# A change to a kernel

A Trainium2 kernel in raw Bass. Each change is traced through the code before it is run; then its result is given, and at the end why.

## The inputs

From the reference program:

~~~python
D_MODEL = 1024
BATCH = 1
SEQ = 512
DEPTH = 1
HEAD_DIM = 64
A_HEADS = 8
A_Q_RANK = 256
A_V_LATENT = 128
IDX_HEADS = 8
IDX_DIM = 64
B_HEADS = 8
D_FF = 2816
MAX_TOPK = 256
Q_BLOCK = 128
ROPE_THETA = 10000.0
EPS = 1e-6
A_WIDTH = A_HEADS * HEAD_DIM
B_WIDTH = B_HEADS * HEAD_DIM
IN_SPLITS = (A_Q_RANK, HEAD_DIM, A_V_LATENT, IDX_DIM, IDX_HEADS,
             B_WIDTH, B_WIDTH, B_WIDTH, D_MODEL, D_MODEL)
IN_COLS = sum(IN_SPLITS)
CHUNK = 64
D_MIX = D_MODEL
M_HEADS = 4
M_WIDTH = D_MIX // 2
M_HEAD_DIM = M_WIDTH // M_HEADS
CONV_WIDTH = 4
A_HEADS_2 = 4
A_WIDTH_2 = D_MIX - M_WIDTH
A_HEAD_DIM = A_WIDTH_2 // A_HEADS_2
A_QK_DIM = A_HEAD_DIM // 2
IN_SIZES = (2 * M_WIDTH, M_WIDTH, M_WIDTH, M_HEADS, M_HEADS, A_WIDTH_2, A_WIDTH_2, A_WIDTH_2)
IN_COLS_2 = sum(IN_SIZES)
IN_SPLITS_2 = tuple(int(s) for s in np.cumsum(IN_SIZES)[:-1])
N_GROUPS = 4
EXPERTS_PER_GROUP = 8
N_EXPERTS = N_GROUPS * EXPERTS_PER_GROUP
TOP_K = 2
D_EXPERT = D_MODEL // 2
def setup_inputs(seed=0):
    out = dict(first_inputs(seed))
    for name, value in second_inputs(seed + 1).items():
        if name != "x":
            out[name + "_2"] = value
    return out
def setup_inputs(seed=0):
    import zlib
    import numpy as np
    out = dict(_drawn_inputs(seed))
    spreads = {}
    factors = {'g_cq': 3.033,
     'g_q_a': 5.344,
     'g_k_a': 6.546,
     'g_ffn2': 3.176,
     'norm1_w_2': 2.833,
     'b_igate_2': 64.0,
     'conv_b_2': 37.592,
     'm_norm_w_2': 40.44,
     'q_norm_w_2': 5.538,
     'k_norm_w_2': 5.764,
     'lambda_k1_2': 64.0,
     'a_norm_w_2': 33.112,
     'b_group_2': 29.056,
     'b_expert_2': 39.336,
     'norm2_w_2': 8.0}
    for name, (base, spread) in spreads.items():
        noise = np.random.default_rng([zlib.crc32(name.encode()), seed]).standard_normal(out[name].shape)
        drawn = base * np.exp(spread * noise) if base else spread * noise
        out[name] = __import__('jax').numpy.asarray(drawn.astype(out[name].dtype))
    for name, factor in factors.items():
        out[name] = (out[name] * factor).astype(out[name].dtype)
    return out
~~~

## The kernel

This version passes the check below. Parts that the changes do not touch are left out, as marked.

~~~python
import collections
import contextlib
import functools
import itertools
import numpy as np
import concourse.bass as bass
from concourse import mybir
F32 = mybir.dt.float32
F32R = mybir.dt.float32r
I32 = mybir.dt.int32
ALU = mybir.AluOpType
ACT = mybir.ActivationFunctionType
# ... lines 13 to 19 left out
NB = 32
BLK = 64
NX = 15
NBIG = 10
BIG = 8192
COLS = {}
def _cols():
    at = 0
# ... lines 28 to 73 left out
        self.t, self.before, self.at = t, before, at
class Ring:
    def __init__(self, tiles):
        self.slots = collections.deque([t, None, n] for n, t in enumerate(tiles))
    def take(self, until):
        t, before, at = self.slots.popleft()
# ... lines 80 to 87 left out
        before, self.until[n] = self.until[n], until
# ... lines 89 to 91 left out
class Counts:
# ... lines 93 to 95 left out
        self.sems, self.n, self.at, self.real, self.engine = {}, {}, {}, False, None
# ... lines 97 to 100 left out
    def did(self, stream, *key, by=1):
        name = stream if by == 16 else self.OWN.get(stream, self.engine)
        n = self.n[name] = self.n.get(name, 0) + by
        if not self.real:
            assert (stream,) + key not in self.at, (stream, key)
            self.at[(stream,) + key] = name, n
        assert self.at[(stream,) + key] == (name, n)
        return self.sem(name), by
    def after(self, stream, *key):
        if not self.real:
            return None, 1
        name, n = self.at[(stream,) + key]
        return self.sem(name), n
class Nothing:
    def then_inc(self, sem, by):
        return self
# ... lines 117 to 119 left out
    def wait_ge(self, sem, value):
        if self.e is not None and self.passed.get(id(sem), 0) < value:
            self.passed[id(sem)] = value
            self.e.wait_ge(sem, value)
# ... lines 124 to 131 left out
    def tensor_tensor(self, *a, **k):
        return self.e.tensor_tensor(*a, **k) if self.e is not None else Nothing()
# ... lines 134 to 151 left out
    def dma_start(self, *a, **k):
        return self.e.dma_start(*a, **k) if self.e is not None else Nothing()
# ... lines 154 to 159 left out
def build(nc, A, out):
    with contextlib.ExitStack() as ctx:
        counts = Counts(nc, ctx)
        did, after = counts.did, counts.after
# ... lines 164 to 172 left out
        def pair(shape, name="t"):
# ... lines 174 to 213 left out
        units = []
        ahead = [AHEAD]
        def unit(parts, k, n, until, whole=False, raw=None):
# ... lines 217 to 229 left out
        def dense(steps, key, parts, K, act, until, ready=None, n=None, raw=None):
# ... lines 231 to 270 left out
        def ffn(gate, up, down, gain, nxt):
# ... lines 272 to 275 left out
            for half in range(2):
                for m in range(11):
                    c0, key = (half * 11 + m) * 128, (gain, half, m)
                    first = half == m == 0
# ... lines 280 to 316 left out
        REG = [(0, 0, 0), (1, 0, 512), (2, 0, 1024), (1, 384, 896)]
        PARTS = ((0, 0, 512), (1, 512, 512), (2, 1024, 256))
        def mixer1():
# ... lines 320 to 443 left out
            def turn_p(p):
                i, _, hh = jobs[2 * p]
# ... lines 446 to 448 left out
            def expand(grp):
                i, g, _ = jobs[4 * grp]
# ... lines 451 to 719 left out
            for m in range(8):
                b = dense(steps, ("wo", m), wcols("w_out", m * 128, 128), 8, mg, ("x", "mix1", m))
                if m == 0:
                    first = steps.pop()
                    continue
                if m == 1:
                    second = steps.pop()
# ... lines 727 to 732 left out
        def mixer2():
# ... lines 734 to 752 left out
            M.raw, cv = sb([128, 515], F32, "raw"), ring(2, [128, 512], "cv")
            M.mq, M.mk = [pair([128, 512], "mq") for _ in range(2)], [pair([128, 512], "mk") for _ in range(2)]
            sos, M.em = ring(2, [128, 512], "so"), sb([128, 512], F32, "em")
            M.sel = sb([128, 4], F32R, "sel")
            assert place[0] <= top_end
# ... lines 758 to 760 left out
            def conv_in(m):
                s = Step("conv_in", m=m, bank=convs[m], y=cv.take(("conv", m)), before=prev[0])
# ... lines 763 to 943 left out
            M.aq.append(pair([128, 512], "aq"))
            M.ak.append(pair([128, 512], "ak"))
            p0, p1 = ring(3, [128, 512], "p0"), ring(2, [128, 512], "p1")
            M.PT = pair([128, 4, 512], "PT")
            M.st = sb([128, 16, 4], F32, "st")
            M.wr = nc.alloc_sbuf_tensor_at("router_weights", [128, 8, 64], F32, offset=x_place + 28672)
            M.fold = nc.alloc_sbuf_tensor_at("router_fold", [128, 36], F32, offset=x_place + 30720)
            probs, outs, M.parts = {}, [0], []
            def add_out(m, half, src, ready):
                if half == 0:
                    b = dense(steps, ("w2o", half, m), wcols("w_out_2", m * 128, 128, 0, 4), 4, src, ("x", "mixh", m), ready)
                else:
                    if m % 4 == 0:
                        M.pair = [unit([(0, wcols("w_out_2", 512 * (m // 4), 512, 4 + 2 * k2, 2))], 2, 512, ("mm", "w2o", 1, m + 3)) for k2 in range(2)]
                    b = banks.take(("x", "mix2", m))
                    add(Step("out_half", key=("w2o", 1, m), unit=M.pair[m % 4 // 2], units=M.pair, m=m, bank=b, ready=ready))
                left.append(Step("add_x", key=(("mixh", "mix2")[half], m), bank=b, m=m, by=None, ready=("mm", "w2o", half, m)))
# ... lines 961 to 1071 left out
            assert outs[0] == 8
            return steps, M
        NGR = 2
        def moe():
# ... lines 1076 to 1078 left out
            M.xt = nc.alloc_sbuf_tensor_at("xt", [128, 4, 1024], F32, offset=M2.ha_place)
            assert M2.ha_end - M2.ha_place == 16384 and M2.ha_place - mark0 == 2 * BIG
            place[0] = M2.ha_end + NBIG * BIG
# ... lines 1082 to 1095 left out
            both = sb([128, 256], F32, "em32")
            M.R["em"], M.R["a32"] = both[:, 0:128].rearrange("p (a n) -> p a n", n=32), both[:, 128:256].rearrange("p (a n) -> p a n", n=32)
            M.R["over"] = both[:, 0:224].rearrange("p (a n) -> p a n", n=7)
            GE = sb([128, 8, 3, NB + NX + 1], F32, "ge")
            M.R["GE"], M.R["ge"], M.R["Br"], M.R["B"] = GE, GE[:, :, 0, :], GE[:, :, 1, 0:NB + NX], GE[:, :, 2, 0:NB + NX]
            M.lgT = M.R["J"][:, :, :].rearrange("p a b -> p (a b)")
            assert place[0] <= rows_at + 4096 * NGR + 4096
# ... lines 1103 to 1113 left out
            add(Step("first", banks=[banks.take(("xT", 0, c)) for c in range(2)]))
            place[0] = x_place
            M.sg, M.hF = [[sb([128, 4 * BLK], F32, name) for _ in range(2)] for name in ("sgT", "hF")]
            M.yo = pair([128, 1024], "yo")
            M.gu = [sb([128, 512], F32, "guS") for _ in range(2)]
            assert place[0] <= x_place + 16384
# ... lines 1120 to 1125 left out
            M.ohr = nc.alloc_sbuf_tensor_at("onehot", [128, 512], F32R, offset=place[0])
            M.oh, M.toks = [sb([128, 512], F32, name) for name in ("oh", "toks")]
            low_end = wH_place + 4096 * NSPLIT
            areas = [(wH_place - 4096 * (NSTAGE - at), until) for _, until, at in stages.slots] + [(wH_place + 4096 * at, until) for _, until, at in highs.slots]
            areas = sorted((at, at + 4096, until) for at, until in areas) + [(place[0], x_place + 49152, ("mm", "aqk", 3, 1))]
            areas += [(mark0, M2.ha_place, ("mm", "w2o", 0, 7)), (M2.ha_end, M2.ha_end + 16384, ("ha", 3)), (M2.ha_end + 16384, M2.ha_end + NBIG * BIG, ("mm", "dval", 3)),
                      (top_end, top_end + 6144, ("mm", "factors"))]
            freed = [("mm", "aqk", 3, 1), ("mm", "dval", 3), ("mm", "w2o", 0, 7), ("ha", 3)] + [("mm", "w2o", 1, m) for m in range(8)] + [("mm", "router"), ("mm", "factors")]
            spots = [low_end - BIG * (k + 1) for k in range((low_end - place[0]) // BIG)] + [mark0, mark0 + BIG] + [M2.ha_end + BIG * k for k in range(NBIG)]
            bigs = []
            for spot in spots:
                over = [until for a, b, until in areas if a < spot + BIG and spot < b]
                bigs.append((max(freed.index(e) for e in over), spot, over))
            bigs.sort()
# ... lines 1140 to 1150 stand in the diff
            xg = {}
            def fetch(n):
                xg[n] = M.xg.take(("mm", "xT", n, 1) if n < NB else ("mm", "xT", n))
                add(Step("fetch", n=n, xg=xg[n]))
            def turn_x(n):
                if n < NB:
                    add(Step("turn_pair", n=n, xg=xg[n], banks=[banks.take(("xT", n, c), at) for c, at in enumerate((2, 4))]))
                else:
                    add(Step("turn_x", n=n, xg=xg[n], bank=banks.take(("xT", n), 2)))
            def of(n, name, c):
                if name == "w_down_2":
                    return A[name][n].rearrange("(p k) n -> p k n", p=128)[:, 2 * c:2 * c + 2, :]
                if n < 2:
                    return A[name][n].rearrange("(k p) n -> p k n", p=128)[:, 4 * c:4 * c + 4, :]
                return A[name][n].rearrange("(c p k) n -> c p k n", c=2, p=128)[c]
            def picked(x, name, c):
                def src(reg):
                    if name == "w_down_2":
                        w = A[name].rearrange("e (p k) n -> e p k n", p=128)[bass.ds(reg, 1), :, 2 * c:2 * c + 2, :]
                    else:
                        w = A[name].rearrange("e (c p k) n -> e c p k n", c=2, p=128)[bass.ds(reg, 1), c]
                    return w.rearrange("e p k n -> (e p) k n")
                return src
# ... lines 1174 to 1176 left out
            def project(n, part):
                if part == 0:
                    gu_banks[n] = banks.take(("gucopy", n), n % 2)
                s = Step("project", n=n, i=part, bank=gu_banks[n])
                s.units = [weights(source(n)(name, part), 4, 512, ("mm", "gu", n, j2, part)) for j2, name in enumerate(("w_gate_2", "w_up_2"))]
                add(s)
            def turn_hid(n):
                add(Step("turn_hid", n=n, bank=banks.take(("mhid", n), 2)))
            def down(n, at=3):
# ... lines 1186 to 1191 stand in the diff
            add(Step("table", bank=ids_bank))
            add(Step("extras"))
            for p in range(1, 1 + NGR):
                fetch(2 * p)
            project(0, 1)
            add(Step("table_shares", bank=banks.take(("rs", 1), 6)))
            HELD = {1: None, 3: None}
            def spread(n, places, held={}):
                uses = [held[i] if i in held else banks.take(("add", n, i), at) for i, at in places]
                add(Step("spread", n=n, places=[(i, use) for (i, _), use in zip(places, uses)]))
# ... lines 1202 to 1204 left out
            for n in range(NB - 2):
# ... lines 1206 to 1228 left out
                down(n)
# ... lines 1230 to 1240 left out
            down(NB - 2)
            down(NB - 1, 0)
            M.main = len(units)
# ... lines 1244 to 1248 left out
            for x in range(NX):
                n, first_unit, first_step = NB + x, len(units), len(steps)
# ... lines 1251 to 1255 left out
                down(n)
# ... lines 1257 to 1259 left out
                for u in units[first_unit:]:
# ... lines 1261 to 1270 left out
        R = M3.R
# ... lines 1272 to 1276 left out
        def store_out(engine, i):
            c, tt = i // 4, i % 4
            engine.wait_ge(*after("add", NB // 2 - 1, i))
            engine.dma_start(out[tt * 128:(tt + 1) * 128, 512 * c:512 * c + 512], xt[:, tt, 512 * c:512 * c + 512]).then_inc(*did("out%d" % (i % 2), i, by=16))
        def pe_program(pe):
# ... lines 1282 to 1285 left out
            def mm3_pair(o, a, b, start, stop):
                for x, y, first, last in ((0, 0, start, False), (0, 1, False, False), (1, 0, False, stop)):
                    for e in range(2):
                        t = pe.matmul(o[e], a[e][x], b[e][y], start=first, stop=last)
                return t
            def both(p, *at):
                return [t[at] for t in p]
            def keep_clock(use, count):
# ... lines 1294 to 1296 left out
                for _ in range(count):
                    pe.matmul(use.t[:, :], rident[:, :], rmats[:, 0:4, :].rearrange("p a b -> p (a b)"), start=True, stop=True, skip_group_check=True)
            def free(use):
                if use.before:
                    pe.wait_ge(*after(*use.before))
            def dense(s):
# ... lines 1303 to 1307 left out
                for k in range(s.K):
# ... lines 1309 to 1312 left out
                    t = mm3(o[:, :], (u.H[:, k, :], u.L[:, k, :]), (s.act[0][:, k, :], s.act[1][:, k, :]), k == 0, k == s.K - 1)
                t.then_inc(*did("mm", *s.key))
            def dense_pair(s):
                for d, k0, k1 in ((0, 0, 7), (1, 0, 7), (0, 7, 8), (1, 7, 8)):
                    g = s.pair[d]
# ... lines 1318 to 1320 left out
                    for k in range(k0, k1):
                        pe.wait_ge(*after("mg", k))
                        t = mm3(g.bank.t[:, :], (g.unit.H[:, k, :], g.unit.L[:, k, :]), (g.act[0][:, k, :], g.act[1][:, k, :]), k == 0, k == g.K - 1)
                    if k1 == 8:
                        t.then_inc(*did("mm", *g.key))
            def down(s):
# ... lines 1327 to 1332 left out
                t.then_inc(*did("mm", "down", *s.key))
# ... lines 1334 to 1365 left out
            def ffn_stage(steps):
                for s in steps:
# ... lines 1368 to 1373 left out
                    elif s.kind == "down":
                        down(s)
# ... lines 1376 to 1378 left out
            def mixer1_stage(steps, M):
                for s in steps:
# ... lines 1381 to 1400 left out
                    elif s.kind == "score":
# ... lines 1402 to 1406 left out
                        mm3_pair([s.banks[e].t[:, 0:W] for e in range(2)], [both(M.qi, slice(64 * e, 64 * e + 64), c, slice(i * 128, (i + 1) * 128)) for e in range(2)],
                                 [both(M.ki, slice(64 * e, 64 * e + 64), slice(0, W)) for e in range(2)], True, True).then_inc(*did("mm", "score", i, n))
                    elif s.kind == "logits":
# ... lines 1410 to 1417 left out
                        mm3_pair([s.banks[e].t[:, 0:W] for e in range(2)], [both(M.qa, slice(64 * e, 64 * e + 64), c, slice(i * 128, (i + 1) * 128)) for e in range(2)],
                                 [both(M.ka, slice(64 * e, 64 * e + 64), slice(0, W)) for e in range(2)], False, True).then_inc(*did("mm", "logits", n))
# ... lines 1420 to 1426 left out
                    elif s.kind == "values":
                        pe.wait_ge(*after("pt", 4 * n + 3))
                        free(s.bank)
                        for q in range(i + 1):
                            t = mm3(s.bank.t[:, :], both(M.va, slice(None), q, slice(None)), both(M.PT, slice(None), q, slice(None), slice(None)), q == 0, q == i)
                        t.then_inc(*did("mm", "values", n))
                    elif s.kind == "expand":
                        keep_clock(s.banks[0], {0: 6}.get(n, 0))
                        pe.wait_ge(*after("ol", n))
                        for c2 in range(2):
                            free(s.banks[c2])
                            mm3(s.banks[c2].t[:, 0:256], both(M.wuv, slice(None), 2 * s.g + c2, slice(None)),
                                both(M.ol, slice(None), slice(256 * c2, 256 * c2 + 256)), True, True).then_inc(*did("mm", "expand", n, c2))
                    elif s.kind == "b1":
# ... lines 1441 to 1443 left out
                        for j in range(4):
                            bk, off, _ = REG[j]
                            z, N = s.z[bk], 512 - 128 * j
                            free(z)
                            mm3(z.t[:, off:off + N], both(M.kb[n % 2], slice(None), slice(128 * j, 128 * j + 128)), both(M.qb, slice(None), slice(128 * j, 512)),
# ... lines 1449 to 1451 left out
                    elif s.kind == "b2":
                        pe.wait_ge(*after("sp", n))
                        for j in range(4):
                            bk, off, _ = REG[j]
# ... lines 1456 to 1462 left out
                    elif s.kind == "b3":
# ... lines 1464 to 1467 left out
                        for j in range(4):
                            o, N = REG[j][2], 512 - 128 * j
                            t = mm3(s.bank.t[:, 128 * j:512], both(M.vb, slice(None), j, slice(c * 128, (c + 1) * 128)),
                                    both(M.SP[n % 2], slice(None), slice(o, o + N)), j == 0, j == 3)
# ... lines 1472 to 1495 left out
            def out_half(s):
                if s.ready and s.m == 0:
                    keep_clock(s.bank, 7)
                pe.wait_ge(*after("w_lo", s.units[1].i))
                free(s.bank)
                at = slice(128 * (s.m % 4), 128 * (s.m % 4) + 128)
                for k in range(4):
                    u = s.units[k // 2]
# ... lines 1504 to 1507 left out
            def mixer2_stage(steps, M):
                for s in steps:
# ... lines 1510 to 1550 left out
                    elif s.kind == "head_scores":
                        k = n % 2
                        pe.wait_ge(*after("conv", 4 + n))
                        for j in range(4):
                            bk, off, _ = REG[j]
                            N = 512 - 128 * j
                            free(s.zs[bk])
                            t = mm3(s.zs[bk].t[:, off:off + N], both(M.mk[k], slice(None), slice(128 * j, 128 * j + 128)),
                                    both(M.mq[k], slice(None), slice(128 * j, 512)), True, True, skip=True)
                        t.then_inc(*did("mm", "mz", n))
                    elif s.kind == "head_values":
# ... lines 1562 to 1570 left out
                        for j in range(4):
                            o, N = REG[j][2], 512 - 128 * j
                            t = mm3(s.bn.t[:, 128 * j:512], both(M.mv, slice(None), j, slice(n * 128, n * 128 + 128)), both(M.S, slice(None), slice(o, o + N)),
# ... lines 1574 to 1583 left out
                    elif s.kind == "dlogits":
# ... lines 1585 to 1590 left out
                        mm3_pair([b.t[:, 0:W] for b in s.banks], [both(M.aq[k], p, slice(128 * i, 128 * i + 128)) for p in po],
                                 [both(M.ak[k], p, slice(0, W)) for p in po], True, False)
# ... lines 1593 to 1600 left out
                    elif s.kind == "dvalues":
# ... lines 1602 to 1605 left out
                        for j in range(4):
                            t = mm3(s.bank.t[:, 128 * j:512], both(M.mv, slice(None), j, slice(n * 128, n * 128 + 128)),
                                    both(M.PT, slice(None), j, slice(128 * j, 512)), j == 0, j == 3)
# ... lines 1609 to 1621 left out
            def expert_steps(steps):
                for s in steps:
# ... lines 1624 to 1634 left out
                    elif s.kind == "project":
# ... lines 1636 to 1638 left out
                        for u in s.units:
                            pe.wait_ge(*after("land%s" % u.raw.at, u.i))
                        for j in range(4):
                            for j2, u in enumerate(s.units):
                                t = pe.matmul(s.bank.t[BLK * j2:BLK * j2 + BLK, :], xF[n % 4][:, 4 * s.i + j, :], u.F[:, j, :],
# ... lines 1644 to 1650 left out
                        for j in range(4):
                            t = pe.transpose(s.bank.t[:, 128 * j:128 * j + 128], cols4[:, :, j], mat("ident"))
                        t.then_inc(*did("mm", "turn_hid", n))
                    elif s.kind == "down":
                        pe.wait_ge(*after("mhid", n))
                        free(s.bank)
                        for j in range(4):
# ... lines 1658 to 1664 stand in the diff
                                          start=j == 0, stop=j == 3).then_inc(*did("mm", "dn", n, j, c))
                    elif s.kind == "lead":
                        c, tt = s.i // 4, s.i % 4
                        pe.wait_ge(*after("add", n - 1, s.i))
                        free(s.bank)
                        pe.matmul(s.bank.t[:, :], mat("ident"), xt[:, tt, 512 * c:512 * c + 512], start=True, stop=False)
                    elif s.kind == "spread":
                        pe.wait_ge(*after("onehot", n))
                        K = 128 if n < NB else BLK
                        for i, use in s.places:
# ... lines 1675 to 1681 left out
                            for part in range(2):
                                t = pe.matmul(use.t[:, :], M3.ohr[0:K, 128 * tt:128 * tt + 128], yo[part][0:K, 512 * c:512 * c + 512],
# ... lines 1684 to 1688 left out
            def moe_stage(steps, M):
                for s in steps:
# ... lines 1691 to 1723 left out
                    elif s.kind == "first":
                        pe.wait_ge(*after("first",))
# ... lines 1726 to 1728 left out
                        for c in range(2):
# ... lines 1730 to 1734 left out
                            t.then_inc(*did("mm", "first", c))
                    elif s.kind == "table":
                        pe.wait_ge(*after("ids_in",))
                        free(s.bank)
                        for k in range(8):
                            t = pe.matmul(s.bank.t[0:BLK, 0:NB + NX], R["J"][:, k, :], R["ge"][:, k, 0:NB + NX], start=k == 0, stop=k == 7)
# ... lines 1741 to 1772 left out
        def act_program(act):
# ... lines 1774 to 1778 left out
            def free(use):
                if use.before:
                    act.wait_ge(*after(*use.before))
            def round_weights(u):
                act.wait_ge(*after("land%d" % u.raw.at, u.i))
                free(u.high)
                act.activation(u.high.t[:, 0:u.size], u.raw.t[0][:, 0:u.size], ACT.Copy).then_inc(*did("w_hi", u.i))
            def weights_to(n):
                while state["unit"] <= min(n, M3.main - 1):
                    if not units[state["unit"]].whole:
                        round_weights(units[state["unit"]])
                    state["unit"] += 1
            def weights_for(u):
                if u.inner:
                    if not u.whole:
# ... lines 1794 to 1849 left out
            def ffn_stage(steps):
                for s in steps:
# ... lines 1852 to 1859 left out
                    elif s.kind == "down":
# ... lines 1861 to 1884 left out
            def mixer1_stage(steps, M):
                for s in steps:
# ... lines 1887 to 1889 left out
                    elif s.kind == "dense_pair":
                        for g in s.pair:
# ... lines 1892 to 1941 left out
                    elif s.kind == "turn_p":
                        for e in range(2):
# ... lines 1944 to 1946 left out
                            src = s.banks[e].t[:, 0:128 * (i + 1)].rearrange("p (s n) -> p s n", n=128)
                            act.activation(M.PT[0][:, 0:i + 1, s.k + e, :], src, ACT.Copy).then_inc(*did("pth", n + e))
# ... lines 1949 to 1984 left out
                    elif s.kind == "b2_exp":
                        act.wait_ge(*after("mm", "b2", n))
                        act.wait_ge(*after("sp", n))
# ... lines 1988 to 2176 left out
            def moe_stage(steps, M):
                for s in steps:
# ... lines 2179 to 2197 left out
                    elif s.kind == "first":
                        for c in range(2):
                            act.wait_ge(*after("mm", "first", c))
# ... lines 2201 to 2236 left out
        def dve_program(dve):
            state = {"unit": 0, "rt": 1}
            def free(use):
                if use.before:
                    dve.wait_ge(*after(*use.before))
            def remainder(u):
                dve.wait_ge(*after("w_hi", u.i))
                dve.tensor_tensor(u.raw.t[1][:, 0:u.size], u.raw.t[0][:, 0:u.size], u.high.t[:, 0:u.size].bitcast(F32), ALU.subtract).then_inc(*did("w_lo", u.i))
# ... lines 2245 to 2270 left out
            def add_x(s):
                key, m = s.key, s.m
                dve.wait_ge(*after(*s.ready))
                if s.by:
                    dve.scalar_tensor_tensor(xT[:, m, :], s.bank.t[:, :], s.by, xT[:, m, :], ALU.mult, ALU.add).then_inc(*did("x", *key))
# ... lines 2276 to 2368 left out
            def mixer1_stage(steps, M):
                for s in steps:
# ... lines 2371 to 2373 left out
                    elif s.kind == "dense_pair":
                        for g in s.pair:
# ... lines 2376 to 2445 left out
                    elif s.kind == "turn_p":
                        for e in range(2):
                            src = s.banks[e].t[:, 0:128 * (i + 1)].rearrange("p (s n) -> p s n", n=128)
                            dve.wait_ge(*after("pth", n + e))
                            low(M.PT[1][:, 0:i + 1, s.k + e, :], src, M.PT[0][:, 0:i + 1, s.k + e, :]).then_inc(*did("pt", n + e))
# ... lines 2451 to 2484 left out
                    elif s.kind == "b1_split":
                        dve.wait_ge(*after("sph", n))
                        low(M.T[n % 2][1][:, :], M.T[n % 2][0][:, :], M.SPH[n % 2][:, :]).then_inc(*did("sp", n))
# ... lines 2488 to 2510 left out
            def mixer2_stage(steps, M):
                for s in steps:
# ... lines 2513 to 2540 left out
                    elif s.kind == "ones_row":
                        dve.memset(M.mr[:, :], 1.0).then_inc(*did("ones_row"))
                        dve.memset(M.raw[:, 0:3], 0.0).then_inc(*did("raw_zero"))
# ... lines 2544 to 2578 left out
                    elif s.kind == "conv_in":
                        x, y = M.raw, s.y.t
# ... lines 2581 to 2583 left out
                        if s.before:
                            dve.wait_ge(*after(*s.before))
# ... lines 2586 to 2662 left out
            def then(ins, *key):
                state["rt"] += 1
                key = key or ("rt", state["rt"])
                ins.then_inc(*did(*key))
                dve.wait_ge(*after(*key))
            def wide(ap, shape, axis=2):
                return ap.unsqueeze(axis).broadcast_to(shape)
            def late(name):
                a, b = LATE[name]
                return lates[:, a:b]
            def router(s, M):
# ... lines 2674 to 2676 left out
                then(dve.tensor_tensor(R["lg"][:, :, :], s.bank.t[:, 0:144].rearrange("p (a n) -> p a n", a=4), wide(rcol[:, :, 0], [128, 4, 36]), ALU.mult), "lg")
                dve.wait_ge(*after("br",))
                then(dve.tensor_tensor(R["lg"][:, :, :], R["lg"][:, :, :], wide(R["br"][:, :], [128, 4, 36], 1), ALU.add))
            def choose(s, M):
                iota, oo, ps = late("iota"), R["oo"], R["ps"]
# ... lines 2682 to 2686 left out
                then(dve.tensor_tensor(R["oh"][:, :, :], G, wide(R["gm"][:, :], [128, 4, 4]), ALU.is_equal))
                then(dve.tensor_tensor(R["oh"][:, :, :], R["oh"][:, :, :], wide(late("first4"), [128, 4, 4], 1), ALU.mult))
                then(dve.tensor_reduce(R["vm"][:, :], R["oh"][:, :, :], AX.X, ALU.max))
                then(dve.tensor_tensor(R["oh"][:, :, :], R["oh"][:, :, :], wide(R["vm"][:, :], [128, 4, 4]), ALU.is_equal))
                then(dve.tensor_scalar(R["oh"][:, :, :], R["oh"][:, :, :], -NEG, NEG, ALU.mult, ALU.add))
                then(dve.tensor_tensor(EM, E4, wide(R["oh"][:, :, :], [128, 4, 4, 8], 3), ALU.add))
# ... lines 2693 to 2705 left out
                then(dve.tensor_tensor(M.oh[:, :].rearrange("p (a n) -> p a n", n=64), wide(R["p1"][:, :, :].rearrange("p a n -> p (a n)"), [128, 8, 64]),
                                       wide(iota, [128, 8, 64], 1), ALU.is_equal), "first")
# ... lines 2708 to 2715 left out
                then(dve.tensor_tensor(R["a4"][:, :, :], G, wide(R["gm"][:, :], [128, 4, 4]), ALU.subtract), "a4")
                then(dve.tensor_tensor(R["v2"][:, :], R["v2"][:, :], R["v1"][:, :], ALU.subtract), "v21")
                then(dve.memset(R["on"][:, :], 1.0))
                then(dve.tensor_tensor(R["m8"][:, :, :], o8, wide(iota[:, 0:32], [128, 8, 32], 1), ALU.mult))
# ... lines 2720 to 2722 left out
                then(dve.tensor_tensor(R["over"][:, :, :], wide(R["ct"][:, :], [128, 32, 7]), wide(iota[:, 1:8], [128, 32, 7], 1), ALU.is_gt))
# ... lines 2724 to 2728 left out
                then(dve.scalar_tensor_tensor(R["a32"][:, :, :], ps[:, :, :], 1.0, wide(R["dx"][:, :], [128, 4, 32], 1), ALU.is_ge, ALU.mult))
                then(dve.tensor_tensor(ps[:, :, :], ps[:, :, :], R["a32"][:, :, :], ALU.add))
                then(dve.tensor_tensor(R["m8"][:, :, :].rearrange("p (q a) n -> p q a n", q=2), oo[:, :, :, :], wide(ps[:, :, :], [128, 2, 4, 32], 1), ALU.mult))
                then(dve.tensor_reduce(R["d8"][:, :], R["m8"][:, :, :], AX.X, ALU.add))
                then(dve.tensor_tensor(R["d8"][:, :], R["d8"][:, :], R["e8"][:, :], ALU.add))
                K = NB + NX
                then(dve.tensor_tensor(R["ge"][:, :, :], wide(R["d8"][:, :], [128, 8, K + 1]), wide(iota[:, 0:K + 1], [128, 8, K + 1], 1), ALU.is_ge))
                then(dve.tensor_reduce(R["c8"][:, :], R["ge"][:, :, :], AX.X, ALU.add))
                then(dve.tensor_tensor(R["j8"][:, :], R["d8"][:, :], R["c8"][:, :], ALU.subtract))
# ... lines 2738 to 2746 stand in the diff
                then(dve.tensor_reduce(R["gw"][:, :], R["a4"][:, :, :], AX.X, ALU.add))
                then(dve.reciprocal(R["gw"][:, :], R["gw"][:, :]))
                dve.wait_ge(*after("v2e",))
                then(dve.tensor_scalar(R["w1"][:, :], R["v2"][:, :], 1.0, None, ALU.add))
                then(dve.reciprocal(R["w1"][:, :], R["w1"][:, :]))
                then(dve.tensor_tensor(R["w1"][:, :], R["w1"][:, :], R["gw"][:, :], ALU.mult))
                then(dve.tensor_tensor(R["w2"][:, :], R["w1"][:, :], R["v2"][:, :], ALU.mult))
            def indices(s, M):
# ... lines 2755 to 2761 left out
                then(dve.tensor_tensor(R["B"][:, :, :], R["Br"][:, :, :], wide(R["w12"][:, :], [128, 8, NB + NX]), ALU.mult), "tables_in")
# ... lines 2763 to 2768 left out
            def extras(M):
                le = M.oh[:, 0:NX * 32].rearrange("p (a b) -> p a b", b=32)
                dve.wait_ge(*after("mm", "first", 1))
                then(dve.tensor_tensor(le, wide(R["cx"][:, :], [128, NX, 32], 1), wide(late("iota")[:, 0:NX], [128, NX, 32]), ALU.is_le))
# ... lines 2773 to 2776 left out
            def expert_steps(steps):
                for s in steps:
# ... lines 2779 to 2788 left out
                    elif s.kind == "turn_x":
# ... lines 2790 to 2792 left out
                        dve.tensor_tensor(xF[n % 4], s.bank.t[:, :].rearrange("p (k n) -> p k n", k=8), wide(gain2[:, :], [128, 8, BLK]), ALU.mult).then_inc(*did("xT", n))
# ... lines 2794 to 2799 left out
                    elif s.kind == "down":
# ... lines 2801 to 2806 left out
                    elif s.kind == "onehot":
                        K, ids = (128, M3.tp[:, n:n + 1]) if n < NB else (BLK, R["tf"][0:BLK, n:n + 1])
# ... lines 2809 to 2813 left out
                        dve.tensor_scalar(M3.ohr[0:K, :], M3.toks[0:K, :], ids, None, ALU.is_equal).then_inc(*did("onehot", n))
# ... lines 2815 to 2872 left out
        def pool_program(pool):
            def ffn_stage(steps):
                for s in steps:
                    if s.kind == "rope_tables":
                        pool.dma_start(posi[:, :], A["positions"].partition_broadcast(128).rearrange("p a n -> p (a n)")).then_inc(*did("pos_in", by=16))
# ... lines 2878 to 2880 left out
            def mixer1_stage(steps, M):
                for s in steps:
                    n = s.n
                    if s.kind == "load_wuv":
                        pool.wait_ge(*after("mm", "down", "g_ffn1", 1, 7))
                        pool.dma_start(M.wuvF[:, :, :], A["w_uv_a"].rearrange("h c d -> c h d")).then_inc(*did("wuv_in", by=16))
                        at = COLS["norm2"][0]
                        for k in range(8):
                            pool.dma_start(gain2[32 * (k % 4):32 * (k % 4) + 32, 4 * (k // 4):4 * (k // 4) + 4],
                                           A["cols"][:, at + k:at + k + 1].rearrange("(l b) o -> l (b o)", b=4), allow_slow_non_contiguous=True).then_inc(*did("gain_in", k, by=16))
                    elif s.kind == "gate":
                        pool.wait_ge(*after("gt", n))
                        pool.dma_start(gate_d[n], s.gt.t[:, :]).then_inc(*did("gst%d" % (n % 2), n, by=16))
                    elif s.kind == "load_gate":
                        pool.wait_ge(*after("gst%d" % (n % 2), n))
                        pool.wait_ge(*after("mm", "logits", 30))
                        if s.sg.before:
                            pool.wait_ge(*after(*s.sg.before))
                        pool.dma_start(s.sg.t[:, :], gate_d[n]).then_inc(*did("sg%d" % s.sg.at, n, by=16))
            def mixer2_stage(steps):
                for s in steps:
                    if s.kind == "load_router":
                        pool.wait_ge(*after("mm", "aqk", 3, 1))
                        pool.dma_start(M2.wr[:, :, :], wcols("w_r", 0, 64)).then_inc(*did("wr_in", by=16))
# ... lines 2905 to 2907 left out
            def expert_steps(steps):
                for s in steps:
                    n, k = s.n, s.n % 2
                    if s.kind == "fetch":
                        K, ids = (128, M3.tok[:, n // 2:n // 2 + 1]) if n < NB else (BLK, M3.tokx[:, n - NB:n - NB + 1])
                        pool.wait_ge(*after("tok" if n < NB else "tokx",))
                        pool.wait_ge(*after("h_rows", 3))
                        if s.xg.before:
                            pool.wait_ge(*after(*s.xg.before))
                        pool.indirect_dma_start(out=s.xg.t[0:K, :], out_offset=None, in_=h_rows[:, :],
                                                in_offset=bass.IndirectOffsetOnAxis(ap=ids, axis=0),
                                                bounds_check=511, oob_is_err=False).then_inc(*did("xg%d" % s.xg.at, n, by=16))
# ... lines 2920 to 2922 left out
            def moe_stage(steps, M):
                late_at = (len(MATS) + len(RMATS)) * 128
                pool.wait_ge(*after("mm", "router"))
                pool.dma_start(M.toks[:, :], A["mats"][:, late_at + NLATE:]).then_inc(*did("toks_in", by=16))
                for s in steps:
                    if s.kind == "store_h":
                        for q in range(2):
                            pool.wait_ge(*after("xt", s.n, q))
                        pool.dma_start(h_rows[s.n * 128:(s.n + 1) * 128, :], xt[:, s.n, :]).then_inc(*did("h_rows", s.n, by=16))
# ... lines 2932 to 2943 left out
                                region(more)
                    pool.passed, counts.engine = seen, "gpsimd_done"
                region(0)
            ffn_stage(ffn1)
            mixer1_stage(mix1, M1)
            ffn_stage(ffn2)
            mixer2_stage(mix2)
            moe_stage(experts, M3)
# ... lines 2952 to 2959 stand in the diff
                if u.raw.before:
                    sp.wait_ge(*after(*u.raw.before))
                for n, (at, src) in enumerate(u.parts):
                    src = src(reg) if callable(src) else src
                    a, b = src.shape[-2], src.shape[-1]
                    last = n == len(u.parts) - 1
                    sp.dma_start(u.raw.t[0][:, at:at + a * b].rearrange("p (a b) -> p a b", a=a), src).then_inc(
                        *did("land%d" % u.raw.at, u.i, *(() if last else ("part", n)), by=16))
            sp.dma_start(cols[:, :], A["cols"]).then_inc(*did("cols_in", by=16))
            for k in range(4):
                sp.dma_start(xT[:, 2 * k:2 * k + 2, :], A["x"][:, 2 * k:2 * k + 2, :]).then_inc(*did("x_in%d" % k, by=16))
                if k == 0:
                    load(units[0])
            nm = len(MATS) * 128
            load(units[1])
            sp.dma_start(mats[:, :, :].rearrange("p a b -> p (a b)"), A["mats"][:, 0:nm]).then_inc(*did("mats_in", by=16))
            load(units[2])
            load(units[3])
            sp.dma_start(rstage[:, :], A["mats"][:, nm:nm + len(RMATS) * 128]).then_inc(*did("rstage", by=16))
            late_at = nm + len(RMATS) * 128
            sp.dma_start(lates[:, :], A["mats"][:, late_at:late_at + NLATE]).then_inc(*did("late_in", by=16))
            small, big = [[u for u in units[4:M3.main] if (u.size > CAP) == k and u not in M1.sooner.values()] for k in (False, True)]
# ... lines 2982 to 2987 left out
            sp.wait_ge(*after("ei",))
            count = sp.value_load(ei[0:1, NX:NX + 1], min_val=0, max_val=NX)
            regs = [sp.value_load(ei[0:1, x:x + 1], min_val=0, max_val=NB - 1) for x in range(NX)]
            def region(x):
                seen = dict(sp.passed)
                with sp.when(count, x):
                    for u in units[M3.main:]:
                        if u.x == x:
                            load(u, regs[x])
                    sp.wait_ge(*after("add", NB + x, 7))
# ... lines 2998 to 3000 left out
                sp.passed = seen
            region(0)
            for i in range(0, 8, 2):
                store_out(sp, i)
            sp.wait_ge(*after("out0", 6))
            sp.wait_ge(*after("out1", 7))
# ... lines 3007 to 3014 left out
        with nc.Block() as block:
            @block.sync
            def _(e):
                run(sp_program, Lane(e), "sync_done")
            @block.tensor
            def _(e):
                run(pe_program, Lane(e), "matmul_done")
            @block.scalar
            def _(e):
                run(act_program, Lane(e), "scalar_done")
            @block.vector
            def _(e):
                run(dve_program, Lane(e), "vector_done")
            @block.gpsimd
            def _(e):
                run(pool_program, Lane(e), "gpsimd_done")
def _layout(inputs):
# ... lines 3032 to 3056 left out
    for k in ("w1_gate", "w1_up", "w1_down", "w2_gate", "w2_up", "w2_down", "w_in", "w_o_a", "w_o_b", "w_out", "w_uq_a",
              "w_q_idx", "w_uv_a", "w_in_2", "w_out_2", "w_gate_2", "w_up_2", "w_down_2"):
# ... lines 3059 to 3077 left out
~~~

## The check

Each version is built for the chip and then run in the instruction-level simulator with its race detector on. The run must end, and the outputs must be finite and agree with the reference within bounds. A version can fail by a data race, a semaphore race, a deadlock, NaN or inf, wrong values, a read of memory that it has not written, or a refusal by the build. The simulator fills memory that was never written with NaN and refuses most reads of bytes that still belong to an earlier tile.

## Change 1, to the kernel above

~~~diff
--- before.py
+++ after.py
@@ -1140,11 +1140,14 @@
             large = Ring([nc.alloc_sbuf_tensor_at(f"large{k}", [128, BIG // 4], F32, offset=spot) for k, (_, spot, _) in enumerate(bigs)])
             for k, (_, _, untils) in enumerate(bigs):
                 large.slots[k][1] = [e for e in dict.fromkeys(untils) if e]
+            spots_at, wholes = [spot for _, spot, _ in bigs], {}
             def weights(src, k, n, until):
                 u = Unit()
                 u.i, u.parts, u.size, u.ahead, u.inner, u.whole = len(units), [(0, src)], k * n, ahead[0], False, True
                 u.raw = large.take([until])
+                u.raw.n = u.raw.at
                 u.raw.at = "B%d" % u.raw.at
+                u.both = u.within = None
                 u.F = u.raw.t[:, :].rearrange("p (k n) -> p k n", k=k)
                 units.append(u)
                 return u
@@ -1186,6 +1189,15 @@
                 s = Step("down", n=n)
                 s.bank = banks.take(("yo", n, 1), at)
                 s.units = [weights(source(n)("w_down_2", c), 2, 1024, ("mm", "dn", n, 2 * c + 1, 1)) for c in range(2)]
+                if n < NB - 1:
+                    first, second = s.units
+                    at = spots_at[first.raw.n]
+                    assert spots_at[second.raw.n] == at + BIG
+                    if at not in wholes:
+                        wholes[at] = nc.alloc_sbuf_tensor_at(f"down{at}", [128, BIG // 2], F32, offset=at)
+                    first.both = wholes[at][:, :].rearrange("p (k n) -> p k n", k=4), A["w_down_2"][n].rearrange("(p k) n -> p k n", p=128), second
+                    second.within = first
+                    first.F, second.F = first.both[0][:, 0:2, :], first.both[0][:, 2:4, :]
                 add(s)
             project(0, 0)
             ids_bank = banks.take(("tokx",), 1)
@@ -1658,7 +1670,7 @@
                             u = s.units[j // 2]
                             if j == 2 and s.inside:
                                 turn_pair(s.inside)
-                            if j % 2 == 0:
+                            if j % 2 == 0 and not u.within:
                                 pe.wait_ge(*after("land%s" % u.raw.at, u.i))
                             for c in range(2):
                                 pe.matmul(s.bank.t[BLK * c:BLK * c + BLK, :], hF[n % 2][:, j * BLK:j * BLK + BLK], u.F[:, j % 2, 512 * c:512 * c + 512],
@@ -2738,9 +2750,9 @@
                 then(dve.tensor_scalar(R["j8"][:, :], R["j8"][:, :], float(BLK), float(BLK), ALU.mult, ALU.add))
                 then(dve.tensor_tensor(R["J"][:, :, :], wide(R["j8"][:, :], [128, 8, 64]), wide(iota, [128, 8, 64], 1), ALU.is_equal))
                 then(dve.tensor_tensor(R["B"][:, :, :], R["ge"][:, :, 0:K], R["ge"][:, :, 1:K + 1], ALU.subtract))
+                then(dve.tensor_tensor(R["ge"][:, :, 0:K], R["B"][:, :, :], wide(late("pair"), [128, 8, K]), ALU.mult), "ids_in")
                 then(dve.tensor_tensor(R["Br"].rearrange("p (q a) n -> p q a n", q=2), R["B"][:, :, :].rearrange("p (q a) n -> p q a n", q=2),
                                        rcol[:, :, 0].unsqueeze(1).unsqueeze(3).broadcast_to([128, 2, 4, K]), ALU.mult))
-                then(dve.tensor_tensor(R["ge"][:, :, 0:K], R["B"][:, :, :], wide(late("pair"), [128, 8, K]), ALU.mult), "ids_in")
                 shares(M)
             def shares(M):
                 dve.wait_ge(*after("a4e",))
@@ -2952,8 +2964,16 @@
         def sp_program(sp):
             def load(u, reg=None):
                 if u.size > CAP:
+                    if u.within:
+                        return
                     for e in u.raw.before:
                         sp.wait_ge(*after(*e))
+                    if u.both:
+                        whole, src, second = u.both
+                        for e in second.raw.before:
+                            sp.wait_ge(*after(*e))
+                        sp.dma_start(whole, src).then_inc(*did("land%s" % u.raw.at, u.i, by=16))
+                        return
                     src = u.parts[0][1]
                     sp.dma_start(u.F, src(reg) if callable(src) else src).then_inc(*did("land%s" % u.raw.at, u.i, by=16))
                     return
~~~

### Trace

1. The diff, hunk by hunk.
- Hunk 1: adds `spots_at` and `wholes`. `weights` saves the slot number as `u.raw.n` and sets `u.both = u.within = None`.
- Hunk 2: in `down(n)` for n < 31, the two w_down_2 units share one tensor `down{at}`, [128, 4096] F32, at the first slot's offset. An assert demands adjacency. The two `F` views become halves of it.
- Hunk 3: PE drops the `land` wait for a unit whose `within` is set.
- Hunk 4: in `choose`, the `ids_in` product into `R["ge"]` now precedes the product into `R["Br"]`.
- Hunk 5: SP `load` returns at once for a `within` unit. For a `both` unit it waits for both slots, issues one DMA and increments only the first slot's semaphore.

2. Sizes. A slot is `[128, BIG // 4]`, that is 2048 floats or 8192 bytes per partition. Gate and up units are 4*512 = 2048 floats, and a down unit is 2*1024 = 2048. The new tensor is `BIG // 2` = 4096 floats, 16384 bytes, from `at` to `at + 2*BIG`. The assert makes that exactly the two slots. The view `(p k) n` with k=4 is [128, 4, 1024]. Planes 0:2 cover bytes 0..8191 and planes 2:4 cover 8192..16383, so each `F` keeps its former bytes. No SBUF growth.

3. Source data. The old source for part c was `rearrange("(p k) n -> p k n", p=128)[:, 2*c:2*c+2, :]` of `A["w_down_2"][n]`. The new one is the whole of it, k = 512/128 = 4. Plane j is row 4p+j in both. PE reads `u.F[:, j % 2, ...]` with `u = s.units[j // 2]`: j=0,1 give planes 0,1 and j=2,3 give planes 2,3. Same values. The DMA is F32 to F32 with 128 partitions outermost, issued from SP, and it neither casts nor accumulates, which the Trainium skill's DMA page allows from GpSimd only. At one descriptor per 16 KiB run the count is far below 65,535 per engine.

4. Does the adjacency assert hold for every n below 31? Takes come in twos: `project` takes two and `down` takes two, in the main part. Starting at slot 0, every pair starts at an even slot if the ring size is even; an odd size would bring pairs (last, 0) and (odd, even). The sizes known are 2 (mark0) + 10 (NBIG) + `(low_end - place[0]) // BIG`. The last term depends on left-out values.
The known spots group well: `M2.ha_end + 16384` onward is one area freed by dval 3, eight spots in ascending order. mark0 and mark0+BIG share w2o 0 7. `M2.ha_end` and the next share ("ha", 3). Those groups have even sizes 8, 2 and 2, barring an overlap with the `top_end` area. The low spots sort by their last event and then by address, and their grouping cannot be formed here. The assert is a real build risk that printed lines neither confirm nor refute.

5. Does the ring index name the spot? `Ring.__init__` enumerates tiles by n, `large` is built from `bigs` in order, and `spots_at` is taken from the same sorted list. `u.raw.n = u.raw.at` is saved before `"B%d"` replaces it. It matches.

6. Name scope in `down(n, at=3)`: `at` is reassigned, but `banks.take(("yo", n, 1), at)` ran earlier. Bank choice is unaffected. The cached tensor name `down{at}` is made once per address through `wholes`.

7. Attributes. `load` reads `u.within` only for `u.size > CAP`, and the PE branch reads it only on down units, which come from `weights`. That function sets both fields on every unit, the extras' included. n=31 and n≥32 keep two DMAs and two waits. Closed by `u.both = u.within = None`.

8. Is the removed wait covered? For n=0, SP does `sp.dma_start(whole, src).then_inc(*did("land%s" ...first..., by=16))`. PE at j=0 has `u.within` None and waits for the first slot's count, which stands for the entire 16 KiB DMA. The skill's DMA page says that the full increment means all data landed. At j=2 there is no wait, but the same PE stream has already passed it. A middle trip, n=15, and the last combined one, n=30, are the same.

9. Does skipping the second slot's increment break its counts? `did` adds 16 only when called, and `after` looks up the key recorded for that unit. Suppose slot 5 holds a second half: its semaphore stays at, say, 16. The next gate unit there records 32 and PE waits for 32. No printed reader asks for the skipped unit's land key; ACT's `weights_to` passes over `whole` units. Could increments from two DMAs overlap on one semaphore? A reload of the first slot waits for its release ("mm", "dn", n, 1, 1), which comes after PE's wait for the full count. A reload of the second waits for dn n,3,1. Both follow the full landing.

10. Overwrite hazard: the combined DMA writes both slots, so it needs both prior readers finished. The two loops over `u.raw.before` and `second.raw.before` do that; both are lists, initially the `untils` and later `[until]`. Releases for a gate occupant are ("mm","gu",n,j2,part), PE completions. No race.

11. Deadlock question: the first half now waits for the second slot's previous occupant. That occupant is one ring length earlier, at least 12 units, so its loads are already issued and PE uses it before reaching this down. The recurring case closes. On the first round the second slot's `untils` are events such as ("mm","w2o",1,m), which depend on small units. The printed list splits `units[4:M3.main]` into `small, big`; the merge is left out. Formerly the second half's wait came one big load later, so trouble needs a needed small unit placed between the two halves. This stays a modest doubt.

12. Reordered `choose`. `then(... R["B"] ...)` reads ge[0:K] and ge[1:K+1], and `then` waits for it before the next op. The ge product reads B and writes GE plane 0; the Br product reads B and rcol and writes GE plane 1. B is plane 2. Neither result feeds the other, so the swap keeps the values. Does a waiter on `ids_in` need Br? PE `table` reads only `R["J"]` and `R["ge"]`, and J is written earlier. Br is read in `indices` by DVE itself, after `then` has waited on its write. While PE reads ge, DVE writes Br in other bytes. The `rt` keys shift identically in both passes.

13. Weighing. Data, bytes and semaphores all close. The riskiest new access is PE's read of the second half without its own land wait; it closes on the first unit's `pe.wait_ge(*after("land%s" ...))`. What remains is the adjacency assert over unseen low spots, ahead of any first-round ordering problem in SP's queue. The forecast is a pass, with a build refusal as the main alternative.

Verdict before the run: it passes the check (chance of passing: 80 in 100).

### Result

The version passed the check. It also gave the right result on a Trainium2 chip.

## Why change 1 passed

A near version read memory that it had not written, or went out of bounds:

~~~text
RuntimeError: Attempt to read data for sbuf tensor large8_288 (id: 245) accessed memory that's potentially conflicting with
  - down112256_298 (line 1197, 
~~~

From that version to this one:

~~~diff
--- before.py
+++ after.py
@@ -1198,4 +1198,5 @@
                     first.both = wholes[at][:, :].rearrange("p (k n) -> p k n", k=4), A["w_down_2"][n].rearrange("(p k) n -> p k n", p=128), second
                     second.within = first
+                    first.F, second.F = first.both[0][:, 0:2, :], first.both[0][:, 2:4, :]
                 add(s)
             project(0, 0)
~~~

The change gives the same 16,384 bytes two names. SP writes both halves in one DMA through `wholes[at][:, :].rearrange("p (k n) -> p k n", k=4)`, while each unit's `F` was built by `weights` on its own ring tensor, `u.raw.t[:, :]`. PE reads `u.F[:, j % 2, ...]`. The line that keeps this right is `first.F, second.F = first.both[0][:, 0:2, :], first.both[0][:, 2:4, :]`: reader and writer then use one tensor.

The near version differs only by lacking that line. Its message says that a read through `large8_288` touched memory potentially conflicting with `down112256_298`. The reader is likely PE's down matmul, since the message names tensors and not an instruction. The deciding rule is the checker's refusal of bytes held under another tile, shown by the message. The addresses are equal by the code, so nothing printed makes the near version's values differ on a chip; not run there.

Order holds too. PE waits for the first unit's full count, which covers the whole DMA, before j=0, so `not u.within` drops nothing needed. SP waits for both slots' `before` lists before it writes. The assert `spots_at[second.raw.n] == at + BIG` held in this build.

The trace in hindsight. The forecast was right. Steps 8 and 10 decided the ordering: one full count covers both halves, and both slots' releases are awaited. Step 2 recounts correctly (2048 and 4096 floats, 8192 and 16384 bytes), but "each `F` keeps its former bytes" treats the reassignment as having no effect, and the trace never says that the name of the tensor read matters to the checker. That was the place where the near version broke. Step 13 accordingly names the dropped wait as the riskiest access. Step 4 left adjacency open over unseen low spots, and step 11 left the first-round merge of small and big loads open; both rested on left-out lines, and the result settles both for this build.

To carry over. When a DMA is changed to write through a new tensor laid over existing slots, check that every later read of what it wrote uses a view of that new tensor: the simulator refuses most reads of those bytes under the old name.
